# A change to a kernel

A Trainium2 kernel in raw Bass. Each change is traced through the code before it is run; then its result is given, and at the end why.

## The inputs

From the reference program:

~~~python
D_MODEL = 1024
BATCH = 1
SEQ = 1024
DEPTH = 1
DEC_BATCH = 8
DEC_SEQ = 1
PAST_LEN = 4096
PAGE_SIZE = 128
R_HEADS = 8
R_HEAD = 64
D_R = R_HEADS * R_HEAD
W_LORA = 64
A_LORA = 64
D_SHIFT = 3 * D_R + W_LORA + A_LORA
RWKV_SPLITS = (D_R, 2 * D_R, 3 * D_R, 3 * D_R + W_LORA)
RWKV_GN_EPS = 64e-5
N_HEADS = 8
N_KV = 2
HEAD_DIM = 64
D_N = N_HEADS * HEAD_DIM
D_KV = N_KV * HEAD_DIM
CMP_LEN = 32
CMP_STRIDE = 16
CMP_RATIO = CMP_LEN // CMP_STRIDE
SEL_BLOCK = 64
SEL_RATIO = SEL_BLOCK // CMP_STRIDE
N_SELECT = 16
WINDOW = 512
Q_BLOCK = 128
N_BRANCH = 3
P_DIM = 256
NORM_EPS = 1e-6
IN_SIZES = (D_SHIFT, D_R, D_N, D_KV, D_KV, D_KV, D_KV, D_KV, D_KV, N_BRANCH * N_HEADS, D_N, 2 * D_MODEL)
IN_SPLITS = tuple(int(c) for c in np.cumsum(IN_SIZES)[:-1])
D_IN = sum(IN_SIZES)
kernel_name = 'hybrid_rwkv7_nsa_decode_step'
~~~

The reference program's inputs, by name, type and shape:

~~~text
x_prompt: float32 [1, 1024, 1024]
x_sample: float32 [8, 1, 1024]
cache_k_cmp: float32 [1, 320, 128, 2, 64]
cache_v_cmp: float32 [1, 320, 128, 2, 64]
cache_k_sel: float32 [1, 320, 128, 2, 64]
cache_v_sel: float32 [1, 320, 128, 2, 64]
cache_k_win: float32 [1, 8, 512, 2, 64]
cache_v_win: float32 [1, 8, 512, 2, 64]
state_wkv: float32 [1, 8, 8, 64, 64]
state_shift: float32 [1, 8, 1664]
page_table: int32 [8, 32]
p_prompt: float32 [1, 1, 1024, 256]
p_sample: float32 [1, 8, 1, 256]
norm_g: float32 [1, 1024]
w_in: float32 [1, 1024, 6040]
rwkv_mu: float32 [1, 1664]
rwkv_w0: float32 [1, 512]
rwkv_wB: float32 [1, 64, 512]
rwkv_a0: float32 [1, 512]
rwkv_aB: float32 [1, 64, 512]
rwkv_k_k: float32 [1, 512]
rwkv_k_a: float32 [1, 512]
rwkv_r_k: float32 [1, 8, 64]
rwkv_ln_w: float32 [1, 512]
rwkv_ln_b: float32 [1, 512]
cmp_w1: float32 [1, 2, 2, 16, 64, 64]
cmp_b1: float32 [1, 2, 64]
cmp_w2: float32 [1, 2, 64, 64]
proj_r: float32 [1, 512, 1024]
proj_n: float32 [1, 512, 1024]
w_out: float32 [1, 1024, 1024]
w_pe: float32 [1, 256, 1024]
pe_norm_g: float32 [1, 1024]
w_pg: float32 [1, 1024, 1024]
final_norm_g: float32 [1024]
~~~

## The kernel

This version passes the check below. Parts that the changes do not touch are left out, as marked.

~~~python
import itertools
from contextlib import ExitStack
import concourse.bass as bass
from concourse import mybir
F32 = mybir.dt.float32
I32 = mybir.dt.int32
ALU = mybir.AluOpType
ACT = mybir.ActivationFunctionType
AX = mybir.AxisListType
P = 128
D = 1024
KC = D // P
# ... lines 13 to 26 left out
OFF_MGR = OFF_ZGN + DR
OFF_MGN = OFF_MGR + D
NEG = -1e30
BIG = 1e30
NORM_EPS = 1e-6
GN_EPS = 64e-5
KAPPA = 0.6065306597126334
V_NG, V_MU, V_W0, V_A0, V_KK, V_KA, V_RK, V_LW, V_LB, V_B1 = 0, 8, 21, 25, 29, 33, 37, 41, 45, 49
NV = 51
class Named:
    pass
class Order:
    def __init__(self, eng, sem):
        self.eng, self.sem, self.n = eng, sem, 0
    def __call__(self, ins):
        self.n += 1
        ins.then_inc(self.sem, 1)
# ... lines 44 to 60 stand in the diff
        self.sem, self.n = sem, 0
    def __call__(self, dma):
        self.n += 1
        dma.then_inc(self.sem, 16)
    def wait(self, eng):
        eng.wait_ge(self.sem, 16 * self.n)
def bc(ap, axis, n):
    a = ap.unsqueeze(axis)
    shape = list(a.shape)
    shape[axis] = n
    return a.broadcast_to(shape)
def keep_clock(nc, k, bank, count):
    for n in range(count):
        nc.tensor.transpose(k.ps[:, bank, n % 4 * P:(n % 4 + 1) * P], k.ident[:], k.ident[:])
def sample_step(nc, k, x, o, ctx):
    NR = NB * 8
    def sb(name, shape):
# ... lines 78 to 169 left out
KV_HALF, KV_PAIRS = KVW // 2, NT // 2
KV_ORDER = (("P1", 0), ("P1", 1), ("P1", 2), ("P1", 3), ("P2", 0),
            ("P5", 0), ("P6", 0), ("P3", 0), ("P7", 0), ("P2", 1),
            ("P5", 1), ("P4", 0), ("P6", 1), ("P3", 1), ("P7", 1), ("P2", 2),
            ("P5", 2), ("P6", 2), ("P3", 2), ("P4", 1), ("P5", 3), ("P6", 3),
            ("P7", 2), ("P3", 3), ("P7", 3), ("P4", 2), ("P2", 3), ("P4", 3))
KV_TURNS = {("P6", 1): ("cmp", 0), ("P3", 1): ("cmp", 1), ("P7", 1): ("near", 0), ("P6", 2): ("cmp", 2), ("P5", 3): ("cmp", 3),
            ("P4", 2): ("cmp", 4), ("P2", 3): ("cmp", 5)}
KV_LAST_TURNS = (("cmp", 6), ("near", 1), ("near", 2), ("cmp", 7), ("near", 3))
KV_ALL_TURNS = tuple(KV_TURNS.values()) + KV_LAST_TURNS
KV_COPIED = [u for u in KV_ORDER if u[0] in ("P1", "P5", "P6", "P4")]
KV_ROWS_AFTER = {("P6", 1): (0, 1, 2), ("P6", 2): (3,), ("P6", 3): (4,), ("P4", 2): (5, 6)}
KV_ADDED = [u for u in KV_ORDER if u[0] in ("P2", "P3", "P7")]
def load_first_kv(sp, k, x):
    rows = x.w_in[0, 0:4 * P, OFF_KV:OFF_KV + KV_HALF].rearrange("(c p) n -> p c n", p=P)
    sp.dma_start(k.cw1[0][:, 0:4 * KV_HALF].rearrange("p (c n) -> p c n", c=4), rows).then_inc(k.in_kv_first, 16)
def project_tokens(nc, k, x, o):
# ... lines 187 to 193 stand in the diff
        w11 = k.cw1[0][:, 0:4 * half].rearrange("p (c n) -> p c n", c=4)
        t0 = sb("w_kv_t0", [P, 4, half])
        t1 = k.cw1[1][:, 0:4 * half].rearrange("p (c n) -> p c n", c=4)
        small = sb("p_small", [P, 512])
        t2 = [k.zT[:, 12, 0:half], k.zT[:, 12, half:2 * half], k.dist_near[:, 0:half], small[:, 0:half]]
        sums = [k.cw1[1][:, 4 * half:4 * half + 512].rearrange("p (a h n) -> p a h n", a=2, h=2)] + [
            k.kT[:, 2:4, n * 2 * P:(n + 1) * 2 * P].rearrange("p a (h n) -> p a h n", h=2) for n in (1, 2, 3)]
        pages_t = sb("pages_t", [NPAGE, NB])
        first, hid = (small[0:HD, n * 4 * NCMP:(n + 1) * 4 * NCMP].rearrange("p (a g c) -> p a g c", a=2, g=2) for n in range(2))
        in_w21, in_w12, in_w22 = ctx.sem("in_w_kv21"), ctx.sem("in_w_kv12"), ctx.sem("in_w_kv22")
        summed, copied, added, w_made, s_made = (ctx.sem(n) for n in (
            "kv_summed", "kv_copied", "kv_added", "kv_weight_sums", "kv_token_sums"))
        s_ps, s_out = ctx.sem("kv_sample_ps"), ctx.sem("kv_sample_out")
        turned, rows_a = ctx.sem("rows_turned"), ctx.sem("rows_by_act")
        in_cwa, in_cwb, in_dist, in_page = ctx.sem("in_cmp_wa"), ctx.sem("in_cmp_wb"), ctx.sem("in_dist"), ctx.sem("in_page_tabs")
        paged, pt_ps, ix_ps, rt_ps, gated, rest = (ctx.sem(n) for n in (
            "pages_float", "pages_turned", "pages_spread", "row_s_turned", "gates", "small_rows"))
        conv, fd, hd_, sd, outp, od = (ctx.sem(n) for n in (
# ... lines 212 to 218 stand in the diff
            return KV_COPIED.index((name, p)) + 1
        def add_no(name, p):
            return KV_ADDED.index((name, p)) + 1
        def tokens(j, kh, p):
            i = 2 * p + j
            return k.xnT[:, 4 * kh:4 * kh + 4, i * P:(i + 1) * P].rearrange("p (a h) n -> p a h n", a=2)
        def block_out(j, h, p):
            return k.kvtok[:, 2 * p + j, h * half:(h + 1) * half]
        @block.sync
        def _(sp):
            def weights(dst, kh, h, sem):
                for c in range(0, 4, 2):
                    r = (4 * kh + c) * P
                    lo = OFF_KV + h * half
                    sp.dma_start(dst[:, c:c + 2, :], x.w_in[0, r:r + 2 * P, lo:lo + half].rearrange("(c p) n -> p c n", p=P)
                                 ).then_inc(sem, 16)
# ... lines 235 to 527 left out
    t["unit_of"] = p[:, None] % 32 // 4 == 2 * np.arange(4)[None] + p[:, None] // 32 % 2
    t["own_row"] = np.where(np.arange(NB)[:, None] == np.arange(NQ)[None, :] // 8, 0.0, BIG)
    t["win_bias"] = slopes * (512 - 4 * p[:, None, None] - np.arange(4)[None, :, None])
    own = np.where((np.arange(NB)[None, :] == np.arange(2 * NB)[:, None] // 2)[:, None, :] & (r[None, :, None] == 0), 0.0, BIG)
    chosen = np.broadcast_to(PAST - r[None, :, None] - 8 * (q % 8)[None, None, :], (2 * NB, 8, NROW))
    t["sel_dist"] = np.concatenate([chosen, own], 2).reshape(2 * NB, 8 * P)
    t["slope_of"] = ((np.arange(2 * NB)[:, None] == np.arange(2 * NB))[:, :, None] * np.tile(slopes, 4)).reshape(2 * NB, -1)
    return {n: np.ascontiguousarray(a, dtype=np.float32) for n, a in t.items()}
RW_TABLES = ("ident2", "upper1", "lower", "level_mask", "gmask", "chunk_mask", "q_scale")
PAGE_TABLES = ("page_of", "mod8")
EARLY_TABLES = RW_TABLES + ("seen", "q_unscale")
Z_FIRST = 3
Z_PAIRS = 5
Z_PRODUCTS = ("P1", "P5", "P6", "P3", "P2", "P7", "P4")
Z_TILES = (12, 4, 0, 8, 1, 5, 9, 2, 6, 10, 3, 7, 11)
def project_input(nc, k, x, o):
    ring, w_ring, cq = 4, 4, TT // 4
# ... lines 545 to 551 stand in the diff
        xt, sq = sb("x_tok", [P, NT + 1, D]), sb("x_sq", [P, D])
        ss, sd, eps = sb("x_ss", [P, NT + 1]), sb("x_sd", [P, NT + 1]), sb("x_eps", [P, 1])
        w = sb("w_z", [P, w_ring, KC, P])
        st_rows = sb("shift_rows", [NB, ZT * P])
        st = sb("shift_T", [P, ZT, NB])
        zlast = sb("z_last", [P, ZT, NB + 1])
        d = sb("z_diff", [P, ring, TT])
        sums = sb("z_sums", [P, 4, KC // 2, P])
        tx = xt[:].rearrange("p a d -> p (a d)")[:, 0:4 * 4 * 2 * cq].rearrange("p (q c i t) -> p q c i t", q=4, c=4, i=2)
        xv = k.xnT[:].rearrange("p c (i h t) -> p c i h t", i=2, h=2)
        root_first = sb("root_first", [P, 1])
        in_vec, zeroed, made, eye_made, vec_t, vec_o = (ctx.sem(n) for n in (
            "in_vec", "const_zeroed", "const_made", "ident_made", "vec_transposed", "vec_copied"))
        in_x = [ctx.sem(f"in_x{i}") for i in range(NT + 1)]
        squared, rooted, rs_done, normed, turned, out_a, out_v = (ctx.sem(n) for n in (
            "x_squared", "x_rooted", "x_rstd", "x_normed", "x_turned", "xt_by_act", "xt_by_dve"))
        in_w = [ctx.sem(f"in_w_z{n}") for n in range(w_ring)]
        in_st, st_t, st_o, in_tabs = ctx.sem("in_shift"), ctx.sem("shift_turned"), ctx.sem("shift_copied"), ctx.sem("in_rw_tabs")
        summed, copied = ctx.sem("z_summed"), ctx.sem("z_copied")
        saved, last_t, last_o = ctx.sem("z_saved"), ctx.sem("z_last_turned"), ctx.sem("z_last_copied")
# ... lines 572 to 578 stand in the diff
                    (V_W0, x.rwkv_w0[0].rearrange("(a p) -> a p", p=P)),
                    (V_A0, x.rwkv_a0[0].rearrange("(a p) -> a p", p=P)),
                    (V_KK, x.rwkv_k_k[0].rearrange("(a p) -> a p", p=P)),
                    (V_KA, x.rwkv_k_a[0].rearrange("(a p) -> a p", p=P)),
                    (V_RK, x.rwkv_r_k[0].rearrange("(a b) p -> a (b p)", b=2)),
                    (V_LW, x.rwkv_ln_w[0].rearrange("(a p) -> a p", p=P)),
                    (V_LB, x.rwkv_ln_b[0].rearrange("(a p) -> a p", p=P)),
                    (V_B1, x.cmp_b1[0]))
        def load_vec(queue, row):
            col, src = row
            n, width = src.shape
            queue.dma_start(rows[col:col + n, 0:width], src).then_inc(in_vec, 16)
        def tokens(i):
            return NB if i == NT else P
        def pair_tile(p, j):
            return Z_TILES[Z_FIRST + 2 * p + j]
        def pair_w(p, j, half):
# ... lines 596 to 943 left out
def side_columns(p):
    return (((OFF_ZGN + p * HD, HD), (OFF_ZGN + (p + 4) * HD, HD)), ((OFF_ZGR + p * P, P),),
            ((OFF_Q + p * HD, HD), (OFF_Q + (p + 4) * HD, HD)))
def load_side(sp, w, sems, w_rows, i):
    at = 0
    for first, width in side_columns(i // 3)[i % 3]:
        sp.dma_start(w[:, i % 2, :, at:at + width], w_rows[:, :, first:first + width]).then_inc(sems[i % 2], 16)
        at += width
def side_landed(i):
    return 16 * sum(len(side_columns(n // 3)[n % 3]) for n in range(i % 2, i + 1, 2))
def side_at(m, slot):
    early = SIDE_EARLY[-1]
    if m < 0:
        return SIDE_EARLY[slot]
    if m == 0:
        return early + sum(SIDE_FIRST[:slot])
    before = early + sum(SIDE_FIRST) + (m - 1) * sum(SIDE_SLOTS)
# ... lines 961 to 967 stand in the diff
        w.lora, w.side = k.lora, k.side_w
        w.sw, w.aa, w.ksq, w.kk, w.ba, w.kp, w.rk, w.cs, w.ei, w.en, w.ex = (sb(f"rw_{n}", [P, HT]) for n in (
            "sw", "aa", "ksq", "kk", "ba", "kp", "rk", "cs", "ei", "en", "ex"))
        w.rn, w.rs = sb("rw_rn", [P, 8]), sb("rw_rs", [P, 8])
        w.ends = sb("rw_ends", [P, 2, 8])
        w.raw = k.last_rows[:, 0:3 * CG].rearrange("p (n a) -> p n a", n=3)
        w.RA, w.BK = sb("rw_RA", [P, 2, 2, 8, HD]), sb("rw_BK", [P, 2, 2, 8, HD])
        w.bon, w.oT = sb("rw_bonus", [P, 2, HT]), sb("rw_oT", [P, 2, HT])
        w.xc, w.sq = sb("rw_xc", [P, HT]), sb("rw_sq", [P, HT])
        w.Lm, w.Lb = sb("rw_Lm", [P, 2, 4, HD]), sb("rw_Lb", [P, 2, 8, HD])
        w.Gbr, w.Gka, w.Gkr = (sb(f"rw_{n}", [P, 2, 4, HD]) for n in ("Gbr", "Gka", "Gkr"))
        w.AY, w.WQ = sb("rw_AY", [P, 2, 4, 2, HD]), sb("rw_WQ", [P, 2, 4, 2, HD])
        w.V, w.B, w.K = (sb(f"rw_{n}", [P, 2, 4, HD]) for n in ("V", "B", "K"))
        w.X, w.XT, w.T1 = (sb(f"rw_{n}", [P, 8, HD]) for n in ("X", "XT", "T1"))
        w.MT, w.Ns, w.Rs = (t[:].rearrange("p (e c) n -> p e c n", e=2) for t in (w.X, w.XT, w.T1))
        w.SC = sb("rw_SC", [P, 17, HD])
        w.s_kxk, w.s_ksq, w.s_kps, w.s_rn = (sb(f"rw_s_{n}", [P, NPAIR, NB]) for n in ("kxk", "ksq", "kps", "rn"))
        w.s_wa = sb("rw_s_wa", [P, 2, NPAIR, NB])
        (s.lw, s.la, s.ssq, s.rnb, s.bonp, s.mean, s.varp, s.rsb) = (ctx.sem(f"rw_{n}_ps") for n in (
            "lora_w", "lora_a", "sumsq", "rnorm", "bonus", "mean", "var", "rstd"))
        (s.l, s.u, s.gk, s.ta, s.tv, s.tb, s.tk, s.y, s.t, s.xtp, s.x, s.wq, s.mn, s.mnr, s.step, s.o, s.st, s.side) = (
            ctx.sem(f"rw_{n}_ps") for n in ("l", "u", "gk", "ta", "tv", "tb", "tk", "y", "t", "xt", "x", "wq", "mn", "mnr", "step", "o",
                                            "state", "side"))
        (s.sgw, s.sga, s.ksqd, s.eid, s.end, s.endsd, s.exd, s.sqd, s.rnroot, s.rsroot) = (ctx.sem(f"rw_{n}_done") for n in (
            "sig_w", "sig_a", "k_squared", "ei", "en", "ends", "ex", "o_squared", "k_root", "o_root"))
        (s.a_out, s.v_out, s.b_out, s.k_out, s.y_out, s.xt_out, s.wq_out, s.o_out, s.side_out) = (
            ctx.sem(f"rw_{n}_out") for n in ("a", "v", "b", "k", "y", "xt", "wq", "o", "side"))
        (s.scan, s.kps, s.rnmax, s.rnd, s.kkd, s.ra1, s.bk1, s.bk0, s.bond, s.cent, s.vard, s.rsd, s.xnd, s.gnd, s.gno) = (
            ctx.sem(f"rw_{n}_done") for n in ("scan", "k_scale", "rn_max", "rn", "kk", "ra1", "bk1", "bk0", "bonus", "centred",
                                              "variance", "rs", "xn", "gn_scaled", "gn_gated"))
        (s.lm, s.xu, s.gbr, s.x0, s.gka, s.t_out, s.x_out, s.mnr_out, s.s_out, s.st_out) = (
            ctx.sem(f"rw_{n}_out") for n in ("lm", "xu", "gbr", "x0", "gk", "t1", "x", "mnr", "s", "st"))
        s.side_turn, s.side_kept, s.side_b = (ctx.sem(f"rw_side_{n}") for n in ("phase_ps", "kept", "odd_out"))
# ... lines 1001 to 1007 stand in the diff
            return slice(m % 2 * HT, (m % 2 + 1) * HT)
        def r_of(m):
            return k.zT[:, m // 2, tok(m)]
        def k_of(m):
            return k.zT[:, 4 + m // 2, tok(m)]
        def v_of(m):
            return k.zT[:, 8 + m // 2, tok(m)]
        def odd_raw(n):
            return w.raw[:, 2 if n == SIDE_KEPT[1] else 1, :]
        def third(g):
            return slice(g % 3 * CG, (g % 3 + 1) * CG)
        def side_home(g):
            return k.zT[:, (4, 0, 8)[g // 3 % 3] + g // 9, third(g)]
        def col(n, m):
            return k.vec[:, n + m // 2:n + m // 2 + 1]
        def chunked(ap):
# ... lines 1024 to 1822 left out
class PromptPlan:
    def __init__(self):
# ... lines 1825 to 1878 left out
        for (n, br, g), m in self.freed.items():
            first = min(s for s, parts in enumerate(self.steps) for part in parts if part[0] == n and part[1] == br)
            assert m is None or where["T", self.last_piece[m]] < where["S", first], (n, br, g, m)
# ... lines 1882 to 1905 left out
                     k.kvtok[:, lo:NT, n * P:(n + 1) * P]))
    for n, dst in enumerate((o.sk_cmp, o.sv_cmp, o.sk_sel, o.sv_sel)):
        k.stores(sp.dma_start(dst[0].rearrange(flat), k.kvtok[0:NB, NT, n * P:(n + 1) * P]))
    for n, (dst, old) in enumerate(((o.sk_win, x.cache_k_win), (o.sv_win, x.cache_v_win))):
        k.stores(sp.dma_start(dst[0, :, 0:511].rearrange("b t g d -> b (t g d)"),
                     old[0, :, 1:512].rearrange("b t g d -> b (t g d)")))
        k.stores(sp.dma_start(dst[0, :, 511].rearrange("b g d -> b (g d)"),
                     k.kvtok[0:NB, NT, (4 + n) * P:(5 + n) * P]))
EARLY_CHUNKS = 16
def gather_chunk(pool, k, x, unit, m, dst, sem):
    cache = (x.cache_k_cmp, x.cache_v_cmp)[unit // 4]
    rows = cache[0].rearrange("n (q j) g d -> (n q) (j g d)", j=16)
    b, hf = 2 * (unit % 4) + m // 2, m % 2
    pool.indirect_dma_start(out=dst.rearrange("p q b -> p (q b)"), out_offset=None, in_=rows,
                            in_offset=bass.IndirectOffsetOnAxis(ap=k.chunk_idx[:, hf, b:b + 1], axis=0)).then_inc(sem, 16)
def early_chunk(k, m):
    return k.xnT[:].rearrange("p a t -> p (a t)")[:, 2 * m * D:2 * (m + 1) * D].rearrange("p (q b) -> p q b", b=32)
# ... lines 1923 to 1929 stand in the diff
        spare = k.kT[:, 0:2, :].rearrange("p a n -> p (a n)")
        pt = sb("probsT", [P, NPT, 512])
        first_m, neg_m, ls = (sb(n, [P, 6 * plan.N]) for n in ("first_min", "neg_max", "row_sums"))
        scored, masked, expd, capped, coef, scaled, pt_ps, pt_a, pt_v, pvd, gatedo = (ctx.sem(n) for n in (
# ... lines 1934 to 1940 stand in the diff
            for n, br, lo, w, first, final in parts:
                for g in range(2):
                    count += 1
                    masked_at[n, br, lo, g] = count
            masked_step.append(count)
        def region(n, br, g, lo, w):
            at = plan.place[n, br, g]
            return spare[:, at - AT_RING + lo:at - AT_RING + lo + w] if at >= AT_RING else probs[:, at + lo:at + lo + w]
        def half(g):
            return slice(g * HD, (g + 1) * HD)
        def column(n, br, g):
            return 6 * n + 2 * br + g
        @block.sync
        def _(sp):
            sp.dma_start(k.xn_dram, k.xnT[:]).then_inc(xn_out, 16)
            w1 = cmp_w1_views(k, "p (j d u e) -> p j d u e", d=2)
            assert load_block_weights(sp, x, w1[0], 0, 0, CW1_SPLIT, in_w1) == BLOCK_DMAS
# ... lines 1958 to 2048 left out
        def _(dve):
            exped = [0]
            def mask(s):
                dve.wait_ge(scored, s + 1)
                at = 0
                for n, br, lo, w, first, final in plan.steps[s]:
# ... lines 2055 to 2058 left out
                    for g in range(2):
# ... lines 2060 to 2062 left out
                        elif plan.freed[n, br, g] is not None:
# ... lines 2064 to 2116 left out
CHUNK_TABLES = ("cmp_bias",)
LATER_TABLES = ("dup8", "slot_no", "block_pos", "slot_of", "own_row", "win_bias", "unit_of")
NPAGE = 32
PAST = 4096
NSLOT = 15
NROW = NSLOT * 8
VRING = 4
NQ = NB * 8
def load_block_weights(sp, x, w1, kv, lo, hi, sem):
    n = 0
    for i in range(4):
        for dh in range(2):
            for u in range(2):
                sp.dma_start(w1[32 * i:32 * i + 32, :, dh, u, :],
                             x.cmp_w1[0, kv, u, lo:hi, 32 * dh:32 * dh + 32, :].rearrange("j d e -> d j e")).then_inc(sem, 16)
                n += 1
    return n
# ... lines 2134 to 2140 stand in the diff
        w2 = k.cw2
        chunks = sb("chunks", [P, ring - 1, 64, 32])
        spare = k.zT[:, 8:13, :].rearrange("p a t -> p (a t)")[:, NB * 2 * P:NB * 2 * P + 2 * D]
        raw = [chunks[:, n] for n in range(ring - 1)] + [spare.rearrange("p (q b) -> p q b", b=32)]
        turned2 = sb("chunksT", [P, 2, 16, 2, 4, 32])
        xn_flat = k.xnT[:].rearrange("p a t -> p (a t)")
        ct = [turned2[:], xn_flat[:, 0:8 * D].rearrange("p (d j g m b) -> p d j g m b", d=2, j=16, g=2, b=32)]
        first, hid = sb("s_first", [HD, 1 + 4 * 256]), sb("s_hid", [HD, 1 + 4 * 256])
        kcT = sb("s_kcT", [P, 2, 256])
        in_tab, in_later, in_w, in_xn = (ctx.sem(n) for n in ("in_tab", "in_later_tabs", "in_cmp_w1v", "in_xnT"))
        in_c = [ctx.sem(f"in_chunks{n}") for n in range(ring)]
# ... lines 2152 to 2160 stand in the diff
            return k.ps[h, 4 * s:4 * s + 4, 0:256].rearrange("p i (m b) -> p i m b", b=32)
        @block.sync
        def _(sp):
            for n in CHUNK_TABLES:
                sp.dma_start(k.tab[n][:], x.tab[n]).then_inc(in_tab, 16)
            sp.wait_ge(tr, 24)
            for i in range(4):
                sp.dma_start(w1v[32 * i:32 * i + 32], k.w1v_dram).then_inc(in_w, 16)
            for n in LATER_TABLES:
                sp.dma_start(k.tab[n][:], x.tab[n]).then_inc(in_later, 16)
            sp.wait_ge(tr, 8 * NU)
            mg_rows = x.w_in[0].rearrange("(c p) n -> p c n", p=P)
            for n in range(2):
                sp.dma_start(spare[:, n * D:(n + 1) * D].rearrange("p (c n) -> p c n", n=P),
                             mg_rows[:, :, OFF_MGR + n * P:OFF_MGR + (n + 1) * P]).then_inc(k.in_mg[n], 16)
            for part in range(4):
                sp.wait_ge(parted, part + 1)
# ... lines 2178 to 2191 left out
        def _(pe):
            def convolve(v, part):
# ... lines 2194 to 2201 left out
                if v == NU - 1:
                    last.then_inc(parted, 1)
# ... lines 2204 to 2232 left out
            for v in range(NU):
                if v:
                    pe.wait_ge(tr, 8 * v + 7)
                else:
                    keep_clock(nc, k, 7, 20)
                    pe.wait_ge(tr_early, 4)
# ... lines 2239 to 2251 left out
                else:
                    pe.wait_ge(tr_early, 8)
# ... lines 2254 to 2265 left out
        def _(act):
# ... lines 2267 to 2277 left out
            for v in range(NU):
# ... lines 2279 to 2281 left out
                else:
                    act.wait_ge(parted, 4)
# ... lines 2284 to 2293 left out
        def _(dve):
# ... lines 2295 to 2307 left out
            def first_turn():
                for dh, late, m in itertools.product(range(2), range(2), range(4)):
# ... lines 2310 to 2312 left out
                    nc.vector.transpose(ct[0][:, dh, js, :, m, :],
                                        early_chunk(k, m).rearrange("p (j g d) b -> p d j g b", g=2, d=2)[:, dh, js]
                                        ).then_inc(tr if late else tr_early, 1)
            def hidden(v):
                if v < NU - 1:
                    dve.wait_ge(conv, v + 1)
                else:
                    dve.wait_ge(parted, 4)
# ... lines 2321 to 2345 left out
class MergeGates:
    def __init__(self, nc, k, x, ctx, banks, place):
        self.nc, self.k, self.banks, self.w, self.in_w = nc, k, banks, place, k.in_mg
        self.summed, self.copied = ctx.sem("mg_summed"), ctx.sem("mg_sigmoid")
        self.rows = x.w_in[0].rearrange("(c p) n -> p c n", p=P)
        self.at, self.out = 0, 0
# ... lines 2352 to 2381 left out
GATE_PRODUCTS = ("P1", "P5", "P6", "P3", "P7", "P2", "P4")
MERGE_UNITS, GATE_UNITS = 8, 4
MERGE_ROUNDS = GATE_UNITS + 2 * (MERGE_UNITS - GATE_UNITS)
def load_merge_pair(sp, k, x, u):
    s, p = u % 2, u % 4
    for j in range(2):
        f = p + 4 * j
        if u < GATE_UNITS:
            lo = OFF_MGN + f * P
            sp.dma_start(k.wq[:, s, j], x.w_in[0].rearrange("(c p) n -> p c n", p=P)[:, :, lo:lo + P]).then_inc(k.in_merge_w[s], 16)
        else:
            cols = slice(f * P, (f + 1) * P)
            sp.dma_start(k.wq[:, s, j, 0:4], x.proj_r[0].rearrange("(c p) n -> p c n", p=P)[:, :, cols]).then_inc(k.in_merge_w[s], 16)
            n_rows = x.proj_n[0].rearrange("(g j d) n -> g d j n", g=2, d=HD)
            for g in range(2):
                sp.dma_start(k.wq[g * HD:(g + 1) * HD, s, j, 4:8], n_rows[g, :, :, cols]).then_inc(k.in_merge_w[s], 16)
def merge_landed(u):
# ... lines 2399 to 2405 stand in the diff
        vw = ring_v[1][:].rearrange("p a n -> p (a n)").rearrange("p (b n) -> p b n", b=NB)
        kw = k.mT[:, 4:8, :].rearrange("p a t -> p (a t)")[:, 0:NB * 4 * P].rearrange("p (b n) -> p b n", b=NB)
        place = k.zT[:, 8:13, :].rearrange("p a t -> p (a t)")
        kT01 = sb("sel_kT", [P, 2, 8, P])
        kT23 = place[:, 0:2 * 8 * P].rearrange("p (u r n) -> p u r n", u=2, r=8)
        kT = [kT01[:, 0], kT01[:, 1], kT23[:, 0], kT23[:, 1]]
        kwT = [kT01[:, 0, 0:4], kT01[:, 0, 4:8], kT01[:, 1, 0:4], kT01[:, 1, 4:8]]
        prob, probT = sb("sel_prob", [P, 8, P]), sb("sel_probT", [P, 8, P])
        dist, slope = sb("sel_dist", [P, 8, P]), sb("slope_of", [P, NBG, HB])
        least, sums, inv = (sb(f"sel_{n}", [P, 4]) for n in ("least", "sums", "inverse"))
        gt = ring_k[0:NBG, 0:2, :].rearrange("p a n -> p (a n)").rearrange("p (a b) -> p a b", b=NBLK)
        eq = ring_k[0:NBG, 2:4, :].rearrange("p a n -> p (a n)").rearrange("p (a b) -> p a b", b=NBLK)
        tie = ring_v[0][0:NBG].rearrange("p a n -> p (a n)").rearrange("p (a b) -> p a b", b=NBLK)
        hot = ring_k[0:NBG, 0, 0:NSLOT * NBLK].rearrange("p (a b) -> p a b", b=NBLK)
        pick = ring_k[0:NBG, 2, 0:NSLOT * NBLK].rearrange("p (a b) -> p a b", b=NBLK)
        pg, imp = sb("p_group", [P, 2, NBG]), sb("importance", [NBG, NBLK])
        pp = ring_k[0:NBG, 1, 0:257]
# ... lines 2423 to 2426 left out
        ob, os_ = sb("o_gated_s", [P, 4, 3, HD]), prob[:, 0, :].rearrange("p (a d) -> p a d", d=HD)
        in_t, in_kw, in_vw, in_d, in_own, in_own1 = (ctx.sem(n) for n in (
            "in_ties", "in_wink", "in_winv", "in_sel_dist", "in_own_rows", "in_own_rows1"))
        in_k = [ctx.sem(f"in_selk{n}") for n in range(4)]
        in_v = [ctx.sem(f"in_selv{q}") for q in range(4)]
        zeroed = ctx.sem("sel_zeroed")
        od, c_lowd, c_turned, c_dgd, c_spread, c_shift, c_exp, c_sums = (ctx.sem(n) for n in (
            "chain_order", "c_low_done", "c_low_turned", "c_diag_done", "c_low_spread", "c_shifted", "c_exped", "c_sums_ps"))
        w_lowd, w_turned, w_dgd, w_spread, w_shift, w_exp, w_sums, w_done = (ctx.sem(n) for n in (
            "w_low_done", "w_low_turned", "w_diag_done", "w_low_spread", "w_shifted", "w_exped", "w_sums_ps", "w_normed"))
        pgd, pt_, dupd, dupr, rowt, rowo, rowc, sp_, idx_ok, distd = (ctx.sem(n) for n in (
            "pg_done", "pg_turned", "pages_dup", "rows_of_pages", "slots_done", "slots_turned", "slots_copied", "slots_spread", "sel_idx_ok",
            "sel_dist_done"))
        wtr, wta, wsc, gd, gp, cpv, wpv, obd = (ctx.sem(n) for n in (
            "wk_turned", "wk_copied", "w_scored", "gate_diag_done", "gate_ps", "c_values", "w_values", "s_gated"))
        ktr, kta, ktv, scd, lowd, expd, ptr_, pta, ptv, pvd = (ctx.sem(n) for n in (
            "sk_turned", "sk_by_act", "sk_by_dve", "sk_scored", "sel_low_done", "sel_exped", "prob_turned", "prob_by_act",
# ... lines 2444 to 2450 stand in the diff
            return (n // 2, slice((n % 2) * HD, (n % 2 + 1) * HD), slice(HB * t, HB * t + HB), slice(HB * (n // 8), HB * (n // 8) + HB))
        @block.sync
        def _(sp):
            sp.dma_start(kw, x.cache_k_win[0].rearrange("b (p r) g d -> p b (r g d)", r=4)).then_inc(in_kw, 16)
            sp.dma_start(tie, x.tab["tie_mask"]).then_inc(in_t, 16)
            sp.wait_ge(zeroed, 4)
            sp.dma_start(dist[0:NBG], x.tab["sel_dist"].rearrange("n (r q) -> n r q", q=P)).then_inc(in_d, 16)
            sp.dma_start(slope[0:NBG], x.tab["slope_of"].rearrange("n (u l) -> n u l", l=HB)).then_inc(in_d, 16)
            for dst, at in ((ring_k, 2 * P), (ring_v[0], 3 * P)):
                sp.dma_start(dst[NROW:P, :, 0:P], bc(k.row_s[:, at:at + P], 1, 4)).then_inc(in_own, 16)
            sp.dma_start(vw, x.cache_v_win[0].rearrange("b (p r) g d -> p b (r g d)", r=4)).then_inc(in_vw, 16)
            for n in range(2, 4):
                mg.load(sp, n)
            sp.wait_ge(wpv, 1)
            sp.wait_ge(in_own, 32)
            sp.dma_start(ring_v[1][NROW:P], ring_v[0][NROW:P]).then_inc(in_own1, 16)
            for n in range(4, KC):
# ... lines 2468 to 2669 left out
        def _(dve):
# ... lines 2671 to 2759 left out
                                        ALU.min).then_inc(lowd, 1)
                dve.wait_ge(ptr_, 2 * q + 2)
                nc.vector.tensor_copy(probT[:, 4:8, :], k.ps[:, 4, :].rearrange("p (r n) -> p r n", n=P)).then_inc(ptv, 1)
            dve.wait_ge(expd, 4)
            order(nc.vector.reciprocal(inv[:], sums[:]))
            order(nc.vector.tensor_tensor(inv[:], inv[:], gate[:, :, 1], ALU.mult))
            dve.wait_ge(pvd, 4)
            order(nc.vector.tensor_tensor(ob[:, :, 1, :], k.ps[:, 5, 0:256].rearrange("p (q d) -> p q d", d=HD),
                                          bc(inv[:], 2, HD), ALU.mult))
            for n in range(2):
                nc.vector.tensor_reduce(os_[:, n, :], ob[:].rearrange("p q a d -> p d (q a)"), AX.X, ALU.add).then_inc(summed, 1)
            dve.wait_ge(turned, 1)
            for B in range(2):
                for g in range(2):
                    d, at = slice(g * HD, (g + 1) * HD), HB * (2 * B + g)
                    z = k.zgn[d, :, NP + 4 * B:NP + 4 * B + 4]
# ... lines 2776 to 2782 stand in the diff
        held = place[:, TT:TT + 6 * CQ].rearrange("p (b i t) -> p b i t", b=3, i=2)
        sums = place[:, 3 * TT:3 * TT + 4 * 512].rearrange("p (q n) -> p q n", q=4)
        xv = k.xnT[:].rearrange("p c (i h t) -> p c i h t", i=2, h=2)
        zv = k.zT[:, 0:8, :].rearrange("p c (i h t) -> p c i h t", i=2, h=2)
        tx = k.w_out[:].rearrange("p c n -> p (c n)")[:, 0:3 * 4 * 2 * CQ].rearrange("p (q c i t) -> p q c i t", q=3, c=4, i=2)
# ... lines 2788 to 2794 stand in the diff
            return u if u < GATE_UNITS else GATE_UNITS + 2 * (u - GATE_UNITS) + 1
        def bank_a(r, i):
            return 2 * (r % 2) + i
        def columns(i, h):
            return slice((2 * i + h) * CQ, (2 * i + h + 1) * CQ)
        def gate_block(f, i, h):
            tile = gate_n[:, f, :] if f < KC - 1 else place[:, 0:TT]
            return tile[:, columns(i, h)]
        def weights(u, j, half):
            if u < GATE_UNITS:
                return wq[:, u % 2, j, 4 * half:4 * half + 4, :]
            return wq[:, u % 2, j].rearrange("p (n c) m -> p n c m", n=2)[:, :, 2 * half:2 * half + 2, :]
        def sums_of(u, q):
            if u < GATE_UNITS:
                return sums[:, q, :].rearrange("p (c m) -> p c m", m=P)
            return sums[:, q, :].rearrange("p (n c m) -> p n c m", n=2, m=P)
# ... lines 2811 to 2816 left out
        def stationary(u, n, name, c):
            j, half = {"P1": (0, 0), "P2": (0, 1), "P4": (1, 1)}.get(name, (None, None))
            if j is None:
# ... lines 2820 to 2969 left out
                if more:
                    operand_sum(u + 1, 2)
                finished(r, 2)
                if more:
                    operand_sum(u + 1, 3)
                if r >= GATE_UNITS:
                    finished(r, 3)
        @block.gpsimd
        def _(pool):
            for r in range(GATE_UNITS + 1, MERGE_ROUNDS, 2):
                u, n = unit_of(r)
                for b, (j, h) in enumerate(((0, 0), (1, 1), (0, 1), (1, 0))):
                    for i in range(2):
                        f = u % 4 + 4 * j
                        pool.wait_ge(gated, 8 * (r - GATE_UNITS) + 2 * b + i + 1)
                        to = k.mT[:, f, columns(i, h)]
                        nc.gpsimd.tensor_tensor(to, to, gate_block(f, i, h), ALU.add).then_inc(joined, 1)
# ... lines 2987 to 2993 stand in the diff
        gpe, gfin, pT = sb("g_pe", [P, D]), sb("g_final", [P, D]), sb("p_T", [P, 2, TT])
        h = sb("h_tok", [P, NT, D])
        pt = h[:, 4:7, :].rearrange("p a n -> p (a n)")[:, 0:(NT + 1) * 2 * P].rearrange("p (i c) -> p i c", c=2 * P)
        dead = wo[:].rearrange("p c n -> p (c n)")
        sg = dead[:, 0:4 * D].rearrange("p (s j n) -> p s j n", s=2, j=2)
        et = dead[:, 4 * D:8 * D].rearrange("p (s j n) -> p s j n", s=2, j=2)
        sums = k.ring_k[:].rearrange("p a n -> p (a n)").rearrange("p (s q c n) -> p s q c n", s=2, q=4, n=P)
        ms, mss, eps, rsm = sb("mean_sq", [P, 3, NT]), sb("mean_sq_s", [P, 3]), sb("norm_eps", [P, 1]), sb("sample_rstd", [P, 2])
        hs, ys, hsT, sgs, junk = sb("h_sample", [P, Q]), sb("y_sample", [P, Q]), sb("h_sample_T", [P, 2, P]), sb("g_sig_s", [P, Q]), sb(
            "squares_s", [P, Q])
        gpes, gfins, quad = sb("g_pe_s", [P, Q]), sb("g_final_s", [P, Q]), sb("same_row", [P, P])
        in_wg = ctx.sem("in_wg")
        in_x = [ctx.sem(f"in_xr{n}") for n in range(NT)]
        in_g, in_xs, in_p = ctx.sem("in_g"), ctx.sem("in_xs"), ctx.sem("in_p")
        zeroed, made, gains, p_t, p_o = (ctx.sem(n) for n in ("fin_zeroed", "same_row_made", "sample_gains", "p_turned", "p_copied"))
        sh_ps, sh_out, sht_ps, sht_out, se_ps, sg_ps, tot = (ctx.sem(n) for n in (
            "s_h_ps", "s_h_summed", "s_ht_ps", "s_ht_copied", "s_e_ps", "s_g_ps", "s_totals"))
        se_sq, se_root, se_rs, ssig, sgat, sge, sy0, sy_sq, sy_root, sy_rs, sy_out = (ctx.sem(n) for n in (
            "s_e_squared", "s_e_rooted", "s_e_recip", "s_sigmoid", "s_gate_e", "s_scale_e", "s_y_summed", "s_y_squared", "s_y_rooted",
            "s_y_recip", "s_y_out"))
        s_made, to_made, tg_made = ctx.sem("operand_sums"), ctx.sem("w_out_sums"), ctx.sem("w_pg_sums")
        h_ps, h_out, ht_ps, ht_out, g_ps, g_copy, g_add, sig = (ctx.sem(n) for n in (
            "h_ps", "h_summed", "ht_ps", "ht_copied", "g_ps", "g_copied", "g_added", "g_sigmoid"))
        e_ps, e_sq, e_root, e_rs, e_t = (ctx.sem(n) for n in ("e_ps", "e_squared", "e_rooted", "e_recip", "e_scaled"))
# ... lines 3018 to 3024 stand in the diff
            return slice(32 * t, 32 * (t + 1)), slice(t * Q, (t + 1) * Q)
        def part(j, half, p):
            n = p + NPR * j
            return k.mT[:, 4 * half:4 * half + 4, n * P:(n + 1) * P]
        def tile_rows(v):
            return slice(((v // 2) + NPR * (v % 2)) * P, ((v // 2) + NPR * (v % 2) + 1) * P)
        def factors(name, u):
            p, s = u % NPR, u % 2
            w = wo if u < NPR else wg
            a = BA[u % 2]
            return {"P1": (part(0, 0, p), w[:, 0:4, cols(0)], a, True),
                    "P5": (sums[:, s, 0], wot[:, 0], BCC, True),
                    "P6": (sums[:, s, 1], wot[:, 1], a, False),
                    "P2": (part(0, 1, p), w[:, 4:8, cols(0)], BB, True),
                    "P7": (sums[:, s, 2], w[:, 0:4, cols(1)], a, False),
                    "P3": (sums[:, s, 3], w[:, 4:8, cols(1)], BCC, False),
                    "P4": (part(1, 1, p), wot[:, 2], a, False)}[name]
# ... lines 3042 to 3481 left out
                if p == NPR - 1:
                    gated_last(0, 1)
            gated(NPR - 1, 0, 1)
            normed(NT - 2)
            normed(NT - 1)
def hybrid_trunk(nc, tables, ins, outs):
    x, o = Named(), Named()
    x.tab = tables
    (x.x_prompt, x.x_sample, x.cache_k_cmp, x.cache_v_cmp, x.cache_k_sel, x.cache_v_sel, x.cache_k_win,
     x.cache_v_win, x.state_wkv, x.state_shift, x.page_table, x.p_prompt, x.p_sample, x.norm_g, x.w_in,
     x.rwkv_mu, x.rwkv_w0, x.rwkv_wB, x.rwkv_a0, x.rwkv_aB, x.rwkv_k_k, x.rwkv_k_a, x.rwkv_r_k,
     x.rwkv_ln_w, x.rwkv_ln_b, x.cmp_w1, x.cmp_b1, x.cmp_w2, x.proj_r, x.proj_n, x.w_out, x.w_pe,
     x.pe_norm_g, x.w_pg, x.final_norm_g) = ins
    (o.y_prompt, o.y_sample, o.pk_cmp, o.pv_cmp, o.pk_sel, o.pv_sel, o.pk_win, o.pv_win, o.p_wkv,
     o.p_shift, o.sk_cmp, o.sv_cmp, o.sk_sel, o.sv_sel, o.sk_win, o.sv_win, o.s_wkv, o.s_shift) = outs
    with ExitStack() as ctx:
        k = Named()
# ... lines 3499 to 3504 stand in the diff
        k.in_merge_w = [ctx.enter_context(nc.semaphore(f"in_merge_w{n}")) for n in range(2)]
        k.in_c0 = [ctx.enter_context(nc.semaphore(f"in_chunks_early{n}")) for n in range(4)]
        k.in_kv_first = ctx.enter_context(nc.semaphore("in_kv_first"))
        k.in_lora = ctx.enter_context(nc.semaphore("in_lora"))
        k.in_side = [ctx.enter_context(nc.semaphore(f"rw_in_side{n}")) for n in range(2)]
        k.ps = ctx.enter_context(nc.psum_tensor("ps", [P, 8, 512], F32))
        k.ident = sb("ident", [P, P])
        k.ones = sb("ones", [P, P])
        k.bdones = sb("bdones", [P, P])
        k.bd64 = sb("bd64", [P, P])
        k.bdrk = sb("bdrk", [P, NPAIR, P])
        k.vec = sb("vec", [P, NV])
        k.omka = sb("omka", [P, NPAIR])
        early = ctx.enter_context(ExitStack())
        def sb(name, shape):
            return early.enter_context(nc.sbuf_tensor(name, shape, F32))
        k.mT = None
# ... lines 3522 to 3615 left out
~~~

## The check

Each version is built for the chip and then run in the instruction-level simulator with its race detector on. The run must end, and the outputs must be finite and agree with the reference within bounds. A version can fail by a data race, a semaphore race, a deadlock, NaN or inf, wrong values, a read of memory that it has not written, or a refusal by the build. The simulator fills memory that was never written with NaN and refuses most reads of bytes that still belong to an earlier tile. The race detector takes semaphore waits and drains, with what follows from them, as order. Queue order serves between TensorE's matmuls and transposes, except in the row-tile case below; on another engine it does not order a compute instruction's write after an earlier compute instruction's read, whatever the distance. It also counts as data races, when nothing orders them, two engines on one PSUM bank and 32-partition quadrant, reads included; two matmuls from different row tiles of one tiling mode into one bank and quadrant; and two Pool instructions in which different Q7 cores both read or both write the same 16 partitions, the cores being counted from each operand's start partition. A wait on an engine's compute instruction covers its earlier compute instructions. Most reads of SBUF or PSUM bytes last written under another tensor's name are refused, padding included.

## Change 1, to the kernel above

~~~diff
--- before.py
+++ after.py
@@ -44,17 +44,21 @@
         self.eng.wait_ge(self.sem, self.n)
         return ins
 class Stage(ExitStack):
-    def __init__(self, nc):
+    def __init__(self, nc, k, last=False):
         super().__init__()
-        self.nc, self.sems = nc, []
+        self.nc, self.k, self.sems, self.last = nc, k, [], last
     def sem(self, name):
         self.sems.append(self.nc.alloc_semaphore(name))
         return self.sems[-1]
+    def block(self):
+        if self.k.past_sems:
+            self.nc.clear_and_free_semaphores(self.k.past_sems)
+        return self.enter_context(self.nc.Block())
     def __exit__(self, *exc):
         done = super().__exit__(*exc)
-        if self.sems and exc[0] is None:
+        self.k.past_sems = self.sems
+        if self.last:
             self.nc.clear_and_free_semaphores(self.sems)
-            self.nc.all_engine_barrier()
         return done
 class Stores:
     def __init__(self, sem):
@@ -187,7 +191,7 @@
     half, quarter, nch = KV_HALF, KVW // 4, NP // 16
     slots = (0, 1, 2, 4)
     B, C, SAMPLE = 6, 7, 5
-    with Stage(nc) as ctx:
+    with Stage(nc, k) as ctx:
         def sb(name, shape):
             return ctx.enter_context(nc.sbuf_tensor(name, shape, F32))
         w21, w12, w22 = sb("w_kv21", [P, 4, half]), sb("w_kv12", [P, 4, half]), sb("w_kv22", [P, 4, half])
@@ -212,7 +216,7 @@
             "cmp_conv", "cmp_first", "cmp_hidden", "cmp_silu", "cmp_out_ps", "cmp_out"))
         w1, w2 = cmp_w1_views(k, "p (a j u e) -> p a j u e", a=2), k.cw2
         one = sample_step(nc, k, x, o, ctx)
-        block = ctx.enter_context(nc.Block())
+        block = ctx.block()
         def after(name, p):
             return KV_ORDER.index((name, p)) + 1
         def copy_no(name, p):
@@ -545,7 +549,7 @@
     order = [(n, g) for g in range(3) for n in range(Z_FIRST)]
     plain = len(order)
     done_at = [1 + order.index((n, 2)) for n in range(Z_FIRST)]
-    with Stage(nc) as ctx:
+    with Stage(nc, k) as ctx:
         def sb(name, shape):
             return ctx.enter_context(nc.sbuf_tensor(name, shape, F32))
         rows = sb("vec_rows", [NV, P])
@@ -572,7 +576,7 @@
         diffed, mixed, lora_in = ctx.sem("z_diffed"), ctx.sem("z_mixed"), ctx.sem("tanh_done")
         q_ps, q_copy, q_add, s_made, t_made, last_d = (ctx.sem(n) for n in (
             "z_pair_ps", "z_pair_copied", "z_pair_added", "z_operands", "z_input_sums", "z_last_diffed"))
-        block = ctx.enter_context(nc.Block())
+        block = ctx.block()
         w_rows = x.w_in[0].rearrange("(c p) n -> p c n", p=P)
         vec_rows = ((V_NG, x.norm_g[0].rearrange("(a p) -> a p", p=P)),
                     (V_MU, x.rwkv_mu[0].rearrange("(a p) -> a p", p=P)),
@@ -961,7 +965,7 @@
     n = before + sum((SIDE_LAST if m == NU else SIDE_SLOTS)[:slot])
     return SIDE_TOTAL if m == NU and slot == len(SIDE_LAST) else n
 def rwkv_prompt(nc, k, x, o):
-    with Stage(nc) as ctx:
+    with Stage(nc, k) as ctx:
         w, s = Named(), Named()
         def sb(name, shape):
             return ctx.enter_context(nc.sbuf_tensor(name, shape, F32))
@@ -1001,7 +1005,7 @@
         s.cx, s.kpd, s.rkd, s.bad, s.ra0, s.lb = (ctx.sem(f"rw_{n}_done") for n in ("cx", "kp", "rk", "ba", "ra0", "lb"))
         s.s_lora, s.s_ssq, s.s_bon, s.s_sig, s.s_root, s.s_act, s.s_dve = (ctx.sem(f"rw_s_{n}") for n in (
             "lora_ps", "sumsq_ps", "bonus_ps", "sigmoid", "root", "kept", "order"))
-        block = ctx.enter_context(nc.Block())
+        block = ctx.block()
         def half(q):
             return slice(q * HD, (q + 1) * HD)
         def tok(m):
@@ -1923,7 +1927,7 @@
 def attend_prompt(nc, k, x, o):
     plan = PromptPlan()
     NPT = AT_SLOTS
-    with Stage(nc) as ctx:
+    with Stage(nc, k) as ctx:
         def sb(name, shape):
             return ctx.enter_context(nc.sbuf_tensor(name, shape, F32))
         probs = sb("probs", [P, AT_RING])
@@ -1934,7 +1938,7 @@
             "scored", "masked", "exped", "capped", "coef", "scaled", "pt_ps", "pt_by_act", "pt_by_dve", "pv_done",
             "o_gated"))
         xn_out, in_w1, v_rows = ctx.sem("xnT_stored"), ctx.sem("in_block_w1"), ctx.sem("cmp_w1v_rows")
-        block = ctx.enter_context(nc.Block())
+        block = ctx.block()
         masked_at, count = {}, 0
         masked_step = []
         for parts in plan.steps:
@@ -2134,7 +2138,7 @@
 BLOCK_DMAS = 16
 def compress_sample(nc, k, x):
     ring, units = 4, [(kv, q) for kv in range(2) for q in range(NB // 2)]
-    with Stage(nc) as ctx:
+    with Stage(nc, k) as ctx:
         def sb(name, shape, dt=F32):
             return ctx.enter_context(nc.sbuf_tensor(name, shape, dt))
         w1k, w1v = cmp_w1_views(k, "p (j d u e) -> p j d u e", d=2), sb("cmp_w1v", [P, 16, 2, 2, HD])
@@ -2152,9 +2156,9 @@
         zeroed, qz, tr, conv, fd, hd, sd, w2p, w2o, scd, sco = (ctx.sem(n) for n in (
             "sc_zeroed", "q_spread", "c_turned",
             "c_conv", "c_first", "c_hidden", "c_silu", "c_w2", "c_w2_out", "c_scored", "c_scores_out"))
-        block = ctx.enter_context(nc.Block())
+        parted, tr_early = ctx.sem("c_conv_parts"), ctx.sem("c_turned_early")
+        block = ctx.block()
         NU = len(units)
-        parted, tr_early = ctx.sem("c_conv_parts"), ctx.sem("c_turned_early")
         def by_block(ap):
             return ap.rearrange("p (m i b) -> p i m b", i=4, b=32)
         def conv_out(h, s):
@@ -2399,7 +2403,7 @@
     return sum(32 if n < GATE_UNITS else 96 for n in range(u % 2, u + 1, 2))
 def attend_sample(nc, k, x):
     NBG, NBLK, HB = 2 * NB, 64, 32
-    with Stage(nc) as ctx:
+    with Stage(nc, k) as ctx:
         def sb(name, shape):
             return ctx.enter_context(nc.sbuf_tensor(name, shape, F32))
         ring_k, ring_v = k.ring_k, [sb("ring_v0", [P, 4, 8 * P]), sb("ring_v1", [P, 4, 8 * P])]
@@ -2444,7 +2448,7 @@
             "prob_by_dve", "sel_values"))
         summed, turned = ctx.sem("s_units_summed"), ctx.sem("s_units_turned")
         mg = MergeGates(nc, k, x, ctx, (6, 7), place[:, 2 * D:4 * D].rearrange("p (r c n) -> p r c n", r=2, n=P))
-        block = ctx.enter_context(nc.Block())
+        block = ctx.block()
         k_rows, v_rows = (c[0].rearrange("n (q r) g d -> (n q) (r g d)", r=8) for c in (x.cache_k_sel, x.cache_v_sel))
         def unit(q, t):
             n = VALUE_UNITS[q][t]
@@ -2776,7 +2780,7 @@
                     src = k.ps[d, 3, at:at + HB].rearrange("p (b h) -> p h b", h=8)[:, 4 * g:4 * g + 4, :]
                     order(nc.vector.tensor_tensor(z, z, src, ALU.mult))
 def merge_branches(nc, k, x):
-    with Stage(nc) as ctx:
+    with Stage(nc, k) as ctx:
         in_w, wq = k.in_merge_w, k.wq
         gate_n = ctx.enter_context(nc.sbuf_tensor("gate_n", [P, KC - 1, TT], F32))
         place = k.zT[:, 8:13, :].rearrange("p a t -> p (a t)")
@@ -2788,7 +2792,7 @@
         in_wo = ctx.sem("in_w_out")
         summed, copied, added, gated, sigd, joined, s_made, tx_made, tz_made = (ctx.sem(n) for n in (
             "m_summed", "m_copied", "m_added", "m_gated", "m_sigmoid", "m_joined", "m_operands", "m_input_sums", "m_branch_sums"))
-        block = ctx.enter_context(nc.Block())
+        block = ctx.block()
         def unit_of(r):
             return (r, 0) if r < GATE_UNITS else (GATE_UNITS + (r - GATE_UNITS) // 2, (r - GATE_UNITS) % 2)
         def last_round(u):
@@ -2987,7 +2991,7 @@
 def finish_tokens(nc, k, x, o):
     Q, LO, NPR = D // 4, NP - 24, NT // 2
     BA, BB, BCC = (0, 1), 2, 3
-    with Stage(nc) as ctx:
+    with Stage(nc, k, last=True) as ctx:
         def sb(name, shape):
             return ctx.enter_context(nc.sbuf_tensor(name, shape, F32))
         wo, wot, wg, we = k.w_out, sb("w_sums", [P, 3, 4, 512]), sb("w_pg", [P, KC, D]), sb("w_pe", [P, 2, D])
@@ -3018,7 +3022,7 @@
         gm_p, gm_v, y0_p, y0_v, y_sq, y_mid, y_root, y_rs, y_out = (ctx.sem(n) for n in (
             "gated_pool", "gated_dve", "y_summed_pool", "y_summed_dve", "y_squared", "y_half_mean", "y_rooted", "y_recip", "y_out"))
         gm_l, y0_l = ctx.sem("gated_last"), ctx.sem("y_summed_last")
-        block = ctx.enter_context(nc.Block())
+        block = ctx.block()
         def cols(n):
             return slice(n * 512, (n + 1) * 512)
         def quarter(t):
@@ -3499,6 +3503,7 @@
         k.tab = {}
         def sb(name, shape, dt=F32):
             return ctx.enter_context(nc.sbuf_tensor(name, shape, dt))
+        k.past_sems = []
         k.stores = Stores(ctx.enter_context(nc.semaphore("stored")))
         k.y_stored = [ctx.enter_context(nc.semaphore(f"y_stored{n}")) for n in range(2)]
         k.in_mg = [ctx.enter_context(nc.semaphore(f"in_mg{n}")) for n in range(2)]
~~~

### Trace

1. The hunks in the diff's order.
- `Stage.__init__` takes `k` and `last`. A new `block()` clears and frees `k.past_sems`, then enters `nc.Block()`. `__exit__` stores its own list in `k.past_sems`, clears it only when `last`, and drops `nc.all_engine_barrier()`.
- `project_tokens`: constructor and block entry.
- `project_input`: the same.
- `rwkv_prompt`: the same.
- `attend_prompt`: the same.
- `compress_sample`: the same, and `parted, tr_early` are now allocated above the block entry.
- `attend_sample`: the same.
- `merge_branches`: the same.
- `finish_tokens`: `last=True` and block entry.
- `hybrid_trunk`: `k.past_sems = []` near the top.
No SBUF tensor, PSUM bank, shape or index changes. Only semaphore lifetimes and one barrier per stage change.

2. Python side. `self.nc, self.k, self.sems, self.last = nc, k, [], last` sets every attribute that `block()` and `__exit__` read. All eight stage functions have `k` as a parameter. `k.past_sems = []` is set before `k.stores`, and so before any stage. At the first stage `if self.k.past_sems:` sees an empty list and clears nothing. `return self.enter_context(self.nc.Block())` returns the same object that `ctx.enter_context(nc.Block())` returned, so `@block.sync` and the rest still bind. Eight constructors and eight block entries are replaced. This closes.

3. Is each list freed exactly once? Name the stages S1 to S8. S1 exits with past = S1 sems. S2 allocates, then `block()` clears S1's. S2's `__exit__` replaces past with S2's list. At S8, `block()` clears S7's, and its `__exit__` stores S8's list and, since `self.last` is true, clears that too. No later `block()` sees S8's list if `finish_tokens` is the final stage. The call sequence is left out, but its name and `last=True` agree with that. In a stage in the middle a list is freed once, because past is overwritten before the next block. This closes.

4. Can a clear overtake a wait or increment of its own stage? In the old code the clear followed `super().__exit__(*exc)` at once, with the explicit barrier only after it. So the ordering of stage n's waits before its clear came from the Block's exit, or from the clear call itself, and not from the removed barrier. The new clear of S1's list is still issued after S1's Block exit and before S2's Block body. Everything that preceded it before precedes it now. DMA increments that land late have no less time than before. The clear-after-wait direction closes on `done = super().__exit__(*exc)`, which still runs first.

5. Can a stage use a semaphore whose clear is not yet ordered with it? The old barrier stood between the clear and the next stage, which could reuse the numbers. Now S2's semaphores are taken through `alloc_semaphore` while S1's are still held, so their numbers are disjoint. The clear of S1's numbers runs beside S2's body, which touches only S2's numbers and the long-lived ones (`k.in_mg`, `k.in_side`, `k.in_c0` and so on, which never enter a Stage list). S3 may receive S1's numbers. Between the clear and S3 lies S2's whole block with its exit, the same join that step 4 rests on. A middle trip shows it: S4's list is cleared on entry to S5's block, S6 reuses it, and S5's exit lies between. The pattern holds as long as every `ctx.sem` call precedes `block()`.

6. Does every allocation precede the block entry? A `ctx.sem` placed after `block()` could receive a number freed a moment earlier, whose clear is not ordered with another engine's first increment. `compress_sample` had exactly that: `parted, tr_early` stood after the Block. `pe.wait_ge(tr_early, 4)` and DVE's `.then_inc(tr if late else tr_early, 1)` are early uses. The hunk moves them above `block = ctx.block()`, so they hold fresh numbers.
- `project_tokens`: `one = sample_step(nc, k, x, o, ctx)` comes before the block.
- `attend_sample`: `mg = MergeGates(...)`, which takes two semaphores in its constructor, comes before the block.
- `rwkv_prompt`: the last list, `s.s_lora...`, is directly before it.
- `finish_tokens`: `gm_l, y0_l` are before it.
- `project_input`, `attend_prompt` and `merge_branches`: their last `ctx.sem` lines precede it.
Bodies left out could hold another allocation, but none is printed. This closes on the printed lines.

7. Two stages' semaphores are now alive together. Does that exceed the 256 per NeuronCore that the Trainium skill's architecture overview gives?
- `rwkv_prompt`: 8 + 18 + 10 + 9 + 15 + 10 + 3 + 6 + 7 = 86.
- `project_input`: 6 + 9 (`NT + 1`) + 7 + 4 + 4 + 2 + 3 + 3 + 6 = 44.
- `project_tokens`: 3 + 5 + 2 + 2 + 4 + 6 + 6 = 28, plus those of `sample_step`, which are left out.
- `attend_prompt`: 11 + 3 = 14.
- `compress_sample`: 4 + 4 + 11 + 2 = 21.
- `attend_sample`: 6 + 4 + 4 + 1 + 8 + 8 + 10 + 8 + 10 + 2 + 2 = 63.
- `merge_branches`: 1 + 9 = 10.
- `finish_tokens`: 1 + 8 + 3 + 5 + 7 + 11 + 3 + 8 + 5 + 9 + 2 = 62.
- Long-lived ones printed: 1 + 2 + 2 + 2 + 4 + 1 + 1 + 2 = 15.
The heaviest pair whose sizes are all printed is 86 + 63 + 15 = 164, even if those two were neighbours. With `project_tokens` beside `rwkv_prompt` it is 86 + 28 + 15 = 129 plus the sample step's own. Some 110 more would be needed before the limit, less whatever the runtime and the builder reserve. A one-token step taking so many is unlikely. The count likely closes, apart from that unseen part and whatever the runtime and the builder reserve.

8. Was the removed barrier also the data order between stages? For example, `load_first_kv` fills `k.cw1[0]` ahead of its stage, but its reader waits on `k.in_kv_first`, a long-lived semaphore that is not cleared here. `load_side` and `load_merge_pair` likewise increment `k.in_side` and `k.in_merge_w`. For engine-to-engine data the Block's exit remains. If the exit were no join, S1's clear in the passing code would have raced with S1's own waits unless the clear call synchronises itself, and that call still stands between stages. Either way a join stays between S1's body and S2's body. Reused SBUF bytes of stage-local tensors rest on the same join.

9. The end of the kernel. The last clear comes after `finish_tokens`' Block, with no barrier behind it. Nothing printed in a stage uses those numbers afterwards, and no allocation from them follows. The long-lived semaphores are released by the outer ExitStack as before and are different numbers. Nothing waits on a cleared one.

10. Weighing. No fault follows from the printed lines. The riskiest new access is the unbarriered clear of stage n's semaphores beside stage n+1's block. It closes because stage n+1 allocated all of its own before `block = ctx.block()`, the moved `parted, tr_early` included, and stage n+2 lies behind another Block exit. The remaining doubts are a semaphore total raised by the unseen `sample_step`, and a Block exit weaker than the old clear implied. The forecast is a pass.

Verdict before the run: it passes the check (chance of passing: 88 in 100).

### Result

The version passed the check.

## Why change 1 passed

A near version failed with a semaphore race:

~~~text
SemaphoreRace: PE (I-14115) waits for semaphore $160 c_turned_early >= 4 but is not ordered after Pool (I-13949) (cleared it to 0), which can make it false again: on hardware the wait may pass before that, after it, or never.
~~~

From that version to this one:

~~~diff
--- before.py
+++ after.py
@@ -2157,7 +2157,7 @@
             "sc_zeroed", "q_spread", "c_turned",
             "c_conv", "c_first", "c_hidden", "c_silu", "c_w2", "c_w2_out", "c_scored", "c_scores_out"))
+        parted, tr_early = ctx.sem("c_conv_parts"), ctx.sem("c_turned_early")
         block = ctx.block()
         NU = len(units)
-        parted, tr_early = ctx.sem("c_conv_parts"), ctx.sem("c_turned_early")
         def by_block(ap):
             return ap.rearrange("p (m i b) -> p i m b", i=4, b=32)
~~~

The weak point is the clear, which no barrier follows any more. `block()` calls `clear_and_free_semaphores(self.k.past_sems)` and then opens the Block at once, so the clear may still be running while the new stage's engines work. It is harmless if that stage holds none of the freed semaphores. This holds when all its `ctx.sem` calls come before `block = ctx.block()`, because the earlier stage's semaphores are still held at that point. A later stage may take the freed ones, but a whole Block lies between.

`compress_sample` allocated `parted, tr_early` below the block line. The near version kept them there. There `tr_early` became `$160`, likely one of the semaphores just freed. The message says PE's wait for `c_turned_early >= 4` (I-14115) is not ordered after Pool's clear (I-13949). That wait is `pe.wait_ge(tr_early, 4)`. Moving the allocation above `block = ctx.block()` removes the reuse, and this version passed. In the kernel before the change the late allocation was safe, since `all_engine_barrier()` followed each clear.

The rule comes from the message: a wait must be ordered after a clear that can falsify it, unless the clear is itself ordered after the wait, as in step 4. The allocation order comes from the code. The chip was not run.

The trace in hindsight. The forecast was right. Step 6 decided it: it found `parted, tr_early` below the Block and named the unordered clear that the near run then showed.

Step 7 is false in "Some 110 more would be needed before the limit": 256 - 129 = 127, counted on the 256 on the core, of which some are reserved. Its other totals recount correctly, among them 86, 63, 62 and 15.

Steps 4, 5 and 8 rested on the Block's exit acting as a join, which is not printed. Step 3 rested on the left-out call order, and steps 6 and 7 on left-out bodies and `sample_step`. The pass settles, for the checker, that the semaphores fit and that no race remains there.

To carry over. When the barrier after a semaphore clear is removed and the clear moves to the next stage's start, check that each of that stage's semaphores is allocated before the clear frees the old ones.
